# Transformer layer with window and memory attention, SSM and product-key experts

A Trainium2 kernel in raw Bass, and a series of changes to it. Each change is traced through the code, then its result is given.

The kernel handles 512 prompt rows and 32 sample rows as five row tiles, in stages that each own SBUF and PSUM tiles: `project`, `attend`, `ssm`, `mix`, `route` and `experts`. Inside a stage every engine has its own instruction stream, and semaphores carry the order: DMAs add 16, compute instructions add 1, and many dependent vector instructions go through a `Chain` on `s_v`. In `attend` the tensor engine forms four heads per unit in `ov` from transposed probabilities in `prT`. In `ssm` the kernel and output matmuls put four of the 32 groups into each of eight banks of `pp`, in the order `g = (n // 2) * 8 + 2 * m + n % 2`. In `route` the vector engine takes the top 16 per half key and compares two sets of 128 codes per row with the numbers 0 to 15 in `iota` to pick expert numbers.

## The inputs

The reference program's inputs, by name, type and shape:

~~~text
x_prompt: float32 [1, 512, 1024]
x_sample: float32 [8, 4, 1024]
state_ssm_re: float32 [1, 8, 32, 64]
state_ssm_im: float32 [1, 8, 32, 64]
cache_win_k: float32 [1, 8, 128, 2, 64]
cache_win_v: float32 [1, 8, 128, 2, 64]
cache_mem_k: float32 [1, 8, 256, 4, 64]
cache_mem_v: float32 [1, 8, 256, 4, 64]
mem_prompt: float32 [1, 256, 1024]
norm1_g: float32 [1, 1024]
w_in: float32 [1, 1024, 1280]
ssm_log_dt: float32 [1, 32, 64]
ssm_a_re: float32 [1, 32, 64]
ssm_a_im: float32 [1, 32, 64]
ssm_b_re: float32 [1, 32, 64, 16]
ssm_b_im: float32 [1, 32, 64, 16]
ssm_c_re: float32 [1, 32, 16, 64]
ssm_c_im: float32 [1, 32, 16, 64]
ssm_d: float32 [1, 32, 16]
w_glu: float32 [1, 512, 512]
b_glu: float32 [1, 512]
swa_q_norm: float32 [1, 64]
swa_k_norm: float32 [1, 64]
swa_sinks: float32 [1, 4]
mem_norm_g: float32 [1, 1024]
w_mem_kv: float32 [1, 1024, 512]
mem_q_norm: float32 [1, 64]
mem_k_norm: float32 [1, 64]
w_out: float32 [1, 1024, 1024]
norm2_g: float32 [1, 1024]
peer_wq: float32 [1, 1024, 2048]
peer_k1: float32 [1, 128, 128]
peer_k2: float32 [1, 128, 128]
peer_u: float32 [1, 16384, 1024]
peer_v: float32 [1, 16384, 1024]
~~~

## The kernel

This version passes the check below. Parts that the changes do not touch are left out, as marked.

~~~python
from contextlib import ExitStack
import numpy as np
import concourse.bass as bass
from concourse import mybir
from concourse.alu_op_type import AluOpType as ALU
ACT = mybir.ActivationFunctionType
AX = mybir.AxisListType
F32 = mybir.dt.float32
BF16 = mybir.dt.bfloat16
U32 = mybir.dt.uint32
P = 128
D = 1024
KD = D // P
SEQ, NSEQ, DSEQ = 512, 8, 4
NSMP = NSEQ * DSEQ
T = SEQ + NSMP
NT = 5
ROWS = [P, P, P, P, NSMP]
HD = 64
EPS = 1e-6
WIN = 128
MEM = 256
G, N, C = 32, 64, 16
GP = G // 2
CH = 8
NJ = SEQ // CH
COLS = NJ + NSEQ
ROWH, ROWK = 6, 10
ZW = 768
UW = 512
PH, PK, TOPK = 8, 128, 16
CAND = 80
BIG = 3.0e38
SLOTS = PH * TOPK
class Chain:
    def __init__(self, eng, sem):
        self.eng, self.sem, self.n = eng, sem, 0
# ... lines 38 to 46 left out
class Stage:
    def __init__(self, nc, name, side="left"):
        self.nc, self.name, self.side, self.ctx = nc, name, side, ExitStack()
# ... lines 50 to 54 left out
    def sb(self, name, shape, dt=F32):
        return self.ctx.enter_context(self.nc.sbuf_tensor(f"sb_{self.name}_{name}", shape, dt, side=self.side))
    def ps(self, name, shape, dt=F32):
        return self.ctx.enter_context(self.nc.psum_tensor(f"sb_{self.name}_{name}", shape, dt))
    def sem(self, name):
        return self.ctx.enter_context(self.nc.semaphore(f"sb_{self.name}_{name}"))
    def block(self):
        return self.nc.Block()
def project(nc, d, K):
    with Stage(nc, "proj") as S:
# ... lines 65 to 69 left out
        g1 = S.sb("g1", [P, 2, KD])
        gains = S.sb("gains", [P, ROWK + 4, HD])
        rope = S.sb("rope", [P, NT, 2, HD])
        square = S.sb("square", [P, 2, D])
        NJOB = NT + 2
# ... lines 75 to 77 left out
        u = S.sb("u", [P, 2, UW])
        sq = S.sb("sq", [P, ROWK, HD])
        hs = S.sb("hs", [P, ROWK])
        hr = S.sb("hr", [P, ROWK])
        rc = S.sb("rc", [P, ROWH, HD])
        rs = S.sb("rs", [P, ROWH, HD])
        zn = S.sb("zn", [P, NJOB, ROWK * HD])
        pz = [S.ps(f"pz{i}", [P, 3 * 512]) for i in range(2)]
        pt = S.ps("pt", [P, 2 * 512])
# ... lines 87 to 106 left out
        with S.block() as block:
            @block.sync
            def _(sp):
# ... lines 110 to 131 left out
                for m in range(2):
                    sp.dma_start(d["p_mem_k"][m * P:(m + 1) * P, :], zn[:, NT + m, 0:256]).then_inc(s_out, 16)
                    sp.dma_start(d["p_mem_v"][m * P:(m + 1) * P, :], K.mv[:, m, :]).then_inc(s_out, 16)
                for i in range(2):
                    sp.wait_ge(s_u[i], 16 * (3 - i))
                sp.wait_ge(s_out, 16 * (2 + 2 * NSEQ + 2 + 4))
            @block.gpsimd
            def _(pool):
                pool.dma_start(K.x[:, 0:4, :], d["x_tok"][0:SEQ, :].rearrange("(i p) n -> p i n", p=P)).then_inc(s_xtok, 16)
                pool.dma_start(K.x[0:NSMP, 4, :], d["x_tok"][SEQ:T, :]).then_inc(s_xtok, 16)
                pool.dma_start(mem_tok[:, :, :], d["mem_tok"]).then_inc(s_xtok, 16)
                pool.dma_start(K.ident[:, :], d["ident"]).then_inc(s_xtok, 16)
            @block.scalar
            def _(act):
# ... lines 146 to 166 left out
                for j in range(NJOB):
# ... lines 168 to 178 left out
                    else:
                        act.activation(K.mv[:, j - NT, :], pz[j % 2][:, 256:512], ACT.Copy, scale=rstd[:, j:j + 1])
                        act.activation(z[:, j % 2, 0:256], pz[j % 2][:, 0:256], ACT.Copy,
                                       scale=rstd[:, j:j + 1]).then_inc(s_z, 1)
                    nh = ROWK if j < NT else 4
                    act.wait_ge(s_hs, j + 1)
                    act.activation(hr[:r, :nh], hs[:r, :nh], ACT.Sqrt, bias=K.eps[:r, 0:1], scale=1.0 / HD).then_inc(s_hq, 1)
                    if j >= 1:
                        out_of_transposes(j - 1)
                out_of_transposes(NJOB - 1)
            @block.vector
            def _(dve):
                step = Chain(dve, s_v)
                dve.memset(ss[:, :], 1.0)
                dve.memset(K.eps[:, :], EPS).then_inc(s_init, 1)
                dve.wait_ge(s_small, 48)
                for k in range(KD):
                    dve.wait_ge(s_k[k], 32)
                    dve.tensor_scalar(xT[:, k, :], xT[:, k, :], g1[:, 0, k:k + 1], None, ALU.mult).then_inc(s_gain, 1)
                dve.wait_ge(s_std, 1)
                dve.reciprocal(rstd[:, :], rstd[:, :]).then_inc(s_rstd, 1)
                dve.wait_ge(s_m[0], 16)
                for k in range(KD):
                    dve.tensor_scalar(memT[:, k, :], memT[:, k, :], g1[:, 1, k:k + 1], None, ALU.mult).then_inc(s_gain, 1)
                for j in range(NJOB):
                    r = rows[j]
                    nh = ROWK if j < NT else 4
                    g0 = 0 if j < NT else ROWK
                    zj = z[:r, j % 2, 0:nh * HD].rearrange("p (h c) -> p h c", c=HD)
                    out = zn[:r, j, 0:nh * HD].rearrange("p (h c) -> p h c", c=HD)
                    dve.wait_ge(s_z, j + 1)
                    step(dve.tensor_tensor(sq[:r, :nh, :], zj, zj, ALU.mult))
                    dve.tensor_reduce(hs[:r, :nh], sq[:r, :nh, :], AX.X, ALU.add).then_inc(s_hs, 1)
                    dve.wait_ge(s_hq, j + 1)
                    step(dve.reciprocal(hr[:r, :nh], hr[:r, :nh]))
                    step(dve.tensor_tensor(out, zj, widen(hr[:r, :nh], 2, HD), ALU.mult))
                    last = dve.tensor_tensor(out, out, gains[:r, g0:g0 + nh, :], ALU.mult)
                    if j < NT:
                        step(last)
                        rot = out[:, 0:ROWH, :]
                        dve.tensor_tensor(rc[:r, :, :], rot, widen(rope[:r, j, 0, :], 1, ROWH), ALU.mult)
                        step(dve.tensor_tensor(rs[:r, :, :], rot, widen(rope[:r, j, 1, :], 1, ROWH), ALU.mult))
                        h = HD // 2
                        dve.tensor_tensor(rot[:, :, 0:h], rc[:r, :, 0:h], rs[:r, :, h:HD], ALU.subtract)
                        last = dve.tensor_tensor(rot[:, :, h:HD], rc[:r, :, h:HD], rs[:r, :, 0:h], ALU.add)
                    last.then_inc(s_zn, 1)
            @block.tensor
# ... lines 226 to 259 left out
def attend(nc, d, K):
    with Stage(nc, "att") as S:
# ... lines 262 to 293 left out
        NU = len(units)
# ... lines 295 to 307 left out
        with S.block() as block:
            @block.sync
            def _(sp):
                sp.dma_start(mask[:, :], d["mask"]).then_inc(s_in, 16)
                sp.dma_start(sinks[:, :], d["sinks"]).then_inc(s_in, 16)
                sp.dma_start(smask[:, :], d["smask"]).then_inc(s_in, 16)
                sp.dma_start(bmask[:, :], d["bmask"]).then_inc(s_in, 16)
                sp.dma_start(kcT[:, :, :], d["kcT"]).then_inc(s_cache, 16)
                sp.dma_start(vc[:, :, :], d["vc"]).then_inc(s_cache, 16)
                sp.dma_start(mcT[:, :, :, :], d["mcT"]).then_inc(s_cache, 16)
                sp.dma_start(mcv[:, :, :, :], d["mcv"]).then_inc(s_cache, 16)
            @block.tensor
            def _(pe):
                def scores(n):
# ... lines 322 to 329 left out
                    for h in range(4):
                        lo, hi = (h % 2) * HD, (h % 2) * HD + HD
                        slot = (h % 2) * 2 + h // 2
                        if kind == "win":
# ... lines 334 to 362 left out
                        pe.transpose(tp[:, 0:P], pr[:, n % 2, 0:P], K.ident[:, :])
                        mm = pe.transpose(tp[0:w - P, P:2 * P], pr[:, n % 2, P:w], K.ident[:, :])
                    mm.then_inc(s_tp, 1)
                def values(n):
                    kind, i = units[n]
                    pe.wait_ge(s_te, n + 1)
                    if n >= 2:
                        pe.wait_ge(s_oe, n - 1)
                    o = ov[:, n % 2, 0:256].rearrange("p (c q) -> p c q", c=2)
                    pT = prT[:, n % 2, :]
                    for h in range(4):
                        for m in range(2):
                            cols = slice((2 * h + m) * P, (2 * h + m + 1) * P)
                            if kind == "win":
                                kv, r = h // 2, h % 2
                                if i == 0 and m == 0:
                                    continue
                                mm = pe.matmul(o[r * HD:r * HD + HD, kv, :], K.v[:, i - 1 + m, kv * HD:kv * HD + HD],
                                               pT[:, cols], start=(m == 0 or i == 0), stop=(m == 1))
                            elif kind == "mem":
                                hp, c = h // 2, h % 2
                                x = c * 2 + hp
                                mm = pe.matmul(o[hp * HD:hp * HD + HD, c, :], K.mv[:, m, x * HD:x * HD + HD],
                                               pT[:, cols], start=(m == 0), stop=(m == 1))
                        if kind == "swin":
                            r, kv = h // 2, h % 2
                            dst = o[r * HD:r * HD + HD, kv, :]
                            pe.matmul(dst[:, 0:NSMP], K.v[0:NSMP, 4, kv * HD:kv * HD + HD],
                                      pT[0:NSMP, P + h * 32:P + h * 32 + 32], start=True, stop=False)
                            for b in range(NSEQ):
                                q = slice(b * DSEQ, (b + 1) * DSEQ)
                                mm = pe.matmul(dst[:, q], vc[:, b, kv * HD:kv * HD + HD],
                                               pT[:, h * 32 + b * DSEQ:h * 32 + (b + 1) * DSEQ],
                                               start=False, stop=(b == NSEQ - 1))
                        elif kind == "smem":
                            hp = h % 2
                            for b in range(NSEQ):
                                q = slice(b * DSEQ, (b + 1) * DSEQ)
                                for m in range(2):
                                    mm = pe.matmul(o[hp * HD:hp * HD + HD, h // 2, q], mcv[:, m, b, h * HD:h * HD + HD],
                                                   pT[:, m * P + h * 32 + b * DSEQ:m * P + h * 32 + (b + 1) * DSEQ],
                                                   start=(m == 0), stop=(m == 1))
                    mm.then_inc(s_ov, 1)
# ... lines 406 to 412 left out
            def _(dve):
                step = Chain(dve, s_v)
                dve.wait_ge(s_in, 64)
                SCALE = float(HD) ** -0.5
                def maxima(n):
# ... lines 418 to 429 left out
                    elif kind == "swin":
                        W = NSEQ * WIN
# ... lines 432 to 504 left out
def two_pi_parts():
    full = 2 * np.pi
    a = 6.28125
    b = float(np.floor((full - a) * 2 ** 20) / 2 ** 20)
    return a, b, float(np.float32(full - a - b))
def ssm(nc, d, K):
    with Stage(nc, "ssm") as S:
# ... lines 512 to 516 left out
        L = S.sb("L", [P, 3, CH + 1, GP])
        Lrev = S.sb("Lrev", [P, 2, CH, GP])
        bb = S.sb("bb", [P, 2, GP, C])
        Q = S.sb("Q", [P, 2, GP, CH + 1, C])
        tmp = S.sb("tmp", [P, 2, GP, CH + 1, C])
        W = S.sb("W", [P, 2, GP, CH, C])
        WT = S.sb("WT", [P, 2, GP, P])
        ZK = S.sb("ZK", [C, G, (CH - 1) * C + P])
        dI = S.sb("dI", [C, G, C])
        MT = S.sb("MT", [P, G, P])
        uch = S.sb("uch", [NJ + 2 * NSEQ, CH, UW])
        U = S.sb("U", [P, G, NJ + 2 * NSEQ])
        V = tmp[:, :, :, :, :].rearrange("p a g t c -> p (a g t c)")[:, 0:2 * GP * (NJ + 2 * NSEQ)]\
# ... lines 530 to 539 left out
        NC = NJ + 2 * NSEQ
        ug = K.y[:, :, :].rearrange("p t c -> p (t c)").rearrange("p (g x) -> p g x", g=G)
        pp = S.ps("pp", [P, 8, 512])
        s_ug = S.sem("chunks_grouped")
        s_in = S.sem("params_landed")
# ... lines 545 to 570 left out
        NB = 8
        UB = 6
        ub = [range(i, min(i + UB, G)) for i in range(0, G, UB)]
        VB = 3
        vb = [range(i, min(i + VB, GP)) for i in range(0, GP, VB)]
        with S.block() as block:
            @block.sync
            def _(sp):
                sp.dma_start(par[:, :, :], d["ssm_par"]).then_inc(s_in, 16)
                sp.dma_start(bc[:, :, :, :], d["ssm_bc"]).then_inc(s_in, 16)
                sp.dma_start(dsk[:, :], d["ssm_d"]).then_inc(s_in, 16)
                sp.dma_start(s0[:, :, :, :], d["ssm_s0"]).then_inc(s_in, 16)
                us = d["u_scratch"]
                sp.dma_start(uch[0:NJ, :, :], us[0:SEQ, :].rearrange("(j t) c -> j t c", t=CH)).then_inc(s_uch, 16)
                sp.wait_ge(s_uz, 1)
                smp = us[SEQ:T, :].rearrange("(b t) c -> b t c", t=DSEQ)
                sp.dma_start(uch[NJ:NJ + NSEQ, 0:DSEQ, :], smp).then_inc(s_uch, 16)
                sp.dma_start(uch[NJ + NSEQ:NC, DSEQ:CH, :], smp).then_inc(s_uch, 16)
                sp.wait_ge(s_z, 1)
                for t in range(CH):
                    o = (CH - 1 - t) * C
                    sp.dma_start(MT[t * C:(t + 1) * C, :, :], ZK[:, :, o:o + P]).then_inc(s_mt, 16)
                sp.wait_ge(s_scan, 1)
                sp.dma_start(d["p_ssm"], fin[:, :, :]).then_inc(s_out, 16)
                sp.wait_ge(s_sf, 1)
                sp.dma_start(d["s_ssm"], sfin[:, :, :, :]).then_inc(s_out, 16)
                sp.wait_ge(s_out, 32)
            @block.scalar
            def _(act):
                act.wait_ge(s_in, 64)
                act.activation(w[:, 0, :], par[:, 0, :], ACT.Exp).then_inc(s_a, 1)
                act.wait_ge(s_b, 1)
                act.activation(w[:, 3, :], w[:, 1, :], ACT.Exp).then_inc(s_a, 1)
                act.wait_ge(s_b, 2)
                act.activation(w[:, 6:8, :], w[:, 4:6, :], ACT.Sin).then_inc(s_a, 1)
                act.wait_ge(s_uch, 48)
                act.activation(ug.rearrange("p g (t c) -> p g t c", c=C), uch[:, :, :].rearrange("p t (g c) -> p g t c", c=C),
                               ACT.Copy).then_inc(s_ug, 1)
                for n, gs in enumerate(ub):
                    act.wait_ge(s_ut, n + 1)
                    k = len(gs)
                    act.activation(U[:, gs[0]:gs[0] + k, :], pp[:, n, 0:k * NC].rearrange("p (g j) -> p g j", j=NC),
                                   ACT.Copy).then_inc(s_ue, 1)
                for n in range(8):
                    act.wait_ge(s_wt, n + 1)
                    act.activation(WT[:, n // 4, (n % 4) * 4:(n % 4) * 4 + 4, :],
                                   pp[:, n, :].rearrange("p (g j) -> p g j", j=P), ACT.Copy).then_inc(s_we, 1)
                for n in range(8):
                    act.wait_ge(s_kt, n + 1)
                    act.activation(ZK[:, :, (CH - 1) * C:].rearrange("p (a m e) x -> p a e m x", m=4, e=2)[:, n // 2, n % 2, :, :], pp[0:C, n, :].rearrange("p (g j) -> p g j", j=P),
                                   ACT.Copy).then_inc(s_ke, 1)
                for n, gs in enumerate(vb):
                    act.wait_ge(s_vm, n + 1)
                    k = len(gs)
                    act.activation(V[:, :, gs[0]:gs[0] + k, :].rearrange("p r g j -> p g r j"),
                                   pp[:, n, 0:k * 2 * NC].rearrange("p (g r j) -> p g r j", r=2, j=NC),
                                   ACT.Copy).then_inc(s_ve, 1)
                for n in range(8):
                    act.wait_ge(s_ym, n + 1)
                    act.activation(K.y[0:COLS, :, :].rearrange("p t (a m e c) -> p a e m t c", m=4, e=2, c=C)[:, n // 2, n % 2, :, :, :],
                                   pp[0:COLS, n, :].rearrange("p (g t c) -> p g t c", t=CH, c=C), ACT.Gelu).then_inc(s_ye, 1)
            @block.vector
            def _(dve):
                step = Chain(dve, s_v)
                tt = dve.tensor_tensor
                dve.memset(ZK[:, :, 0:(CH - 1) * C], 0.0)
                dve.memset(L[:, 0, 0, :], 1.0)
                step(dve.memset(L[:, 1:3, 0, :], 0.0))
                dve.wait_ge(s_in, 64)
                dve.wait_ge(s_a, 1)
# ... lines 641 to 724 left out
                dve.wait_ge(s_ke, 8)
                k0 = ZK[:, :, (CH - 1) * C:CH * C]
                tt(k0, k0, dI[:, :, :], ALU.add).then_inc(s_z, 1)
                dve.wait_ge(s_ve, len(vb))
# ... lines 729 to 737 left out
            def _(pool):
                n = 0
                pool.memset(uch[NJ:NC, :, :], 0.0).then_inc(s_uz, 1)
                pool.wait_ge(s_in, 64)
                pool.wait_ge(s_wt, 8)
                pool.tensor_copy(SPv[:, :, :, NJ:COLS], s0[:, :, :, :])
                pool.memset(SPv[:, :, :, 0:1], 0.0).then_inc(s_g, 1)
                n += 1
                pool.wait_ge(s_A, 1)
                pool.wait_ge(s_ve, len(vb))
                for j in range(NJ):
                    pool.wait_ge(s_g, n)
                    pool.tensor_tensor(prod[:, :, :, :], A8[:, :, :, :], widen(SPv[:, :, :, j], 1, 2), ALU.mult).then_inc(s_g, 1)
                    n += 1
                    pool.wait_ge(s_g, n)
                    pool.tensor_tensor(part[:, :, :], prod[:, :, 0, :], prod[:, :, 1, :], ALU.add).then_inc(s_g, 1)
                    n += 1
                    pool.wait_ge(s_g, n)
                    dst = SPv[:, :, :, j + 1] if j + 1 < NJ else fin[:, :, :]
                    pool.tensor_tensor(dst, part[:, :, :], V[:, :, :, j], ALU.add).then_inc(s_g, 1)
                    n += 1
                pool.wait_ge(s_g, n)
                pool.engine_nop().then_inc(s_scan, 1)
            @block.tensor
            def _(pe):
                pe.wait_ge(s_ug, 1)
                for n, gs in enumerate(ub):
                    for m, g in enumerate(gs):
                        mm = pe.transpose(pp[:, n, m * NC:(m + 1) * NC], ug[:, g, :], K.ident[:NC, :NC])
                    mm.then_inc(s_ut, 1)
                pe.wait_ge(s_w, 1)
                for n in range(8):
                    if n < len(ub):
                        pe.wait_ge(s_ue, n + 1)
                    for m in range(4):
                        mm = pe.transpose(pp[:, n, m * P:(m + 1) * P],
                                          W[:, n // 4, (n % 4) * 4 + m, :, :].rearrange("p t c -> p (t c)"), K.ident[:, :])
                    mm.then_inc(s_wt, 1)
                pe.wait_ge(s_q, 1)
                for n in range(8):
                    pe.wait_ge(s_we, n + 1)
                    for m in range(4):
                        g = (n // 2) * 8 + 2 * m + n % 2
                        h = slice((g % 2) * N, (g % 2) * N + N)
                        for ri in range(2):
                            mm = pe.matmul(pp[0:C, n, m * P:(m + 1) * P], bb[h, ri, g // 2, :], Q[h, ri, g // 2, 0:CH, :],
                                           start=(ri == 0), stop=(ri == 1))
                    mm.then_inc(s_kt, 1)
                for n, gs in enumerate(vb):
                    pe.wait_ge(s_ke, n + 1)
                    for m, gp in enumerate(gs):
                        for e in range(2):
                            h = slice(e * N, e * N + N)
                            for ri in range(2):
                                mm = pe.matmul(pp[h, n, (m * 2 + ri) * NC:(m * 2 + ri + 1) * NC], WT[:, ri, gp, h],
                                               U[:, gp * 2 + e, :], start=True, stop=True)
                    mm.then_inc(s_vm, 1)
                pe.wait_ge(s_mt, 16 * CH)
                pe.wait_ge(s_scan, 1)
                for n in range(8):
# ... lines 798 to 800 left out
                    for m in range(4):
                        g = (n // 2) * 8 + 2 * m + n % 2
                        h = slice((g % 2) * N, (g % 2) * N + N)
                        o = pp[0:COLS, n, m * P:(m + 1) * P]
                        pe.matmul(o, U[:, g, 0:COLS], MT[:, g, :], start=True, stop=False)
                        for ri in range(2):
                            mm = pe.matmul(o, SPv[h, ri, g // 2, :], Q[h, ri, g // 2, 1:CH + 1, :], start=False, stop=(ri == 1))
                    mm.then_inc(s_ym, 1)
def mix(nc, d, K):
    with Stage(nc, "mix", "right") as S:
# ... lines 811 to 817 left out
        ss = S.sb("ss", [P, NT])
        pp = S.ps("pp", [P, 2, 2, 512])
        pq = S.ps("pq", [P, 4, 512])
        s_in = S.sem("glu_landed")
# ... lines 822 to 835 left out
        with S.block() as block:
            @block.sync
            def _(sp):
                sp.dma_start(wg[:, :, :], d["w_glu"]).then_inc(s_in, 16)
                sp.dma_start(bg[:, :], d["b_glu"]).then_inc(s_in, 16)
                sp.dma_start(g2[:, :], d["g2"]).then_inc(s_in, 16)
                sp.dma_start(wo[:, :, :], d["w_out"]).then_inc(s_wo, 16)
            @block.tensor
            def _(pe):
# ... lines 845 to 873 left out
                for i in range(NT):
# ... lines 875 to 877 left out
                    for k in range(KD):
                        for c in range(2):
                            mm = pe.matmul(pp[:r, i % 2, c, :], K.mixedT[:, k, i * P:i * P + r], wo[:, k, c * 512:(c + 1) * 512],
                                           start=(k == 0), stop=(k == KD - 1))
                    mm.then_inc(s_om, 1)
# ... lines 883 to 916 left out
            def _(dve):
                step = Chain(dve, s_v)
                for n in range(8):
                    co, th = n // 2, n % 2
                    dve.wait_ge(s_sg, n + 1)
                    prompt = K.mixedT[:, co, 0:SEQ].rearrange("p (j t) -> p t j", t=CH)[:, th * 4:(th + 1) * 4, :]
                    ins = dve.tensor_tensor(prompt, yT[:, co, th * 4:(th + 1) * 4, 0:NJ], sg[:, n % 2, :, 0:NJ], ALU.mult)
                    if th == 0:
                        smp = K.mixedT[:, co, SEQ:T].rearrange("p (b t) -> p t b", t=DSEQ)
                        ins = dve.tensor_tensor(smp, yT[:, co, 0:DSEQ, NJ:COLS], sg[:, n % 2, :, NJ:COLS], ALU.mult)
                    ins.then_inc(s_gl, 1)
                for i in range(NT):
                    r = ROWS[i]
                    dve.wait_ge(s_om, i + 1)
                    dve.tensor_tensor(K.x[:r, i, :], K.x[:r, i, :], pp[:r, i % 2, :, :].rearrange("p a b -> p (a b)"),
                                      ALU.add).then_inc(s_h, 1)
                    dve.wait_ge(s_std, i + 1)
                    step(dve.reciprocal(ss[:r, i:i + 1], ss[:r, i:i + 1]))
                    dve.scalar_tensor_tensor(K.xn[:r, i, :], K.x[:r, i, :], ss[:r, i:i + 1], g2[:r, :], ALU.mult,
                                             ALU.mult).then_inc(s_xn, 1)
def route(nc, d, K):
    with Stage(nc, "route") as S:
        wq = S.sb("wq", [P, KD, PH * 256])
        keys = S.sb("keys", [P, 2, PK])
        qT = S.sb("qT", [P, 2 * PH, T])
        iota = S.sb("iota", [P, TOPK], BF16)
        NH2 = 2 * PH
        val = S.sb("val", [P, NH2, TOPK])
        idx = S.sb("idx", [P, NH2, TOPK], U32)
        idxb = S.sb("idxb", [P, NH2, TOPK], BF16)
        left = S.sb("left", [P, 4, PK])
        cand = S.sb("cand", [P, PH, CAND])
        cleft = S.sb("cleft", [P, 4, CAND])
        top = S.sb("top", [P, PH, TOPK])
        pos = S.sb("pos", [P, SLOTS], U32)
        t32 = S.sb("t32", [P, SLOTS], U32)
        f = S.sb("f", [P, 5, SLOTS])
        rcb = S.sb("rcb", [P, 2, SLOTS], BF16)
        hot = S.sb("hot", [P, SLOTS, TOPK], BF16)
        pick = S.sb("pick", [P, SLOTS, TOPK], BF16)
        ex = S.sb("ex", [P, PH, TOPK])
        dn = S.sb("dn", [P, PH])
        pq = S.ps("pq", [P, 2, 512])
        pqs = S.ps("pqs", [P, 2, 512])
        psc = S.ps("psc", [P, 4, 512])
        s_wq = [S.sem(f"wq{k}_landed") for k in range(4)]
        s_keys = S.sem("keys_landed")
        s_qm = S.sem("queries_summed")
        s_qe = S.sem("queries_out")
        s_sc = S.sem("scores")
        s_sr = S.sem("scores_read")
        s_e = S.sem("exps")
        s_d = S.sem("differences")
        s_v = S.sem("dve_chain")
        with S.block() as block:
            @block.sync
            def _(sp):
                sp.dma_start(keys[:, :, :], d["keys"]).then_inc(s_keys, 16)
                sp.dma_start(iota[:, :], d["iota"]).then_inc(s_keys, 16)
                for q in range(4):
                    sp.dma_start(wq[:, :, q * 512:(q + 1) * 512], d["wq"][:, :, q * 512:(q + 1) * 512]).then_inc(s_wq[q], 16)
            @block.tensor
            def _(pe):
                for m in range(NH2):
                    if m % 4 == 0:
                        pe.wait_ge(s_wq[m // 4], 16)
                    if m >= 2:
                        pe.wait_ge(s_qe, m - 1)
                    for k in range(KD):
                        pe.matmul(pq[:, m % 2, :], wq[:, k, m * P:(m + 1) * P], K.xnT[:, k, 0:SEQ], start=(k == 0), stop=(k == KD - 1))
                        mm = pe.matmul(pqs[:, m % 2, 0:NSMP], wq[:, k, m * P:(m + 1) * P], K.xnT[:, k, SEQ:T],
                                       start=(k == 0), stop=(k == KD - 1))
                    mm.then_inc(s_qm, 1)
                pe.wait_ge(s_keys, 32)
                pe.wait_ge(s_qe, NH2)
                for i in range(NT):
                    r = ROWS[i]
                    for b in range(4):
                        n = i * 4 + b
                        if n >= 4:
                            pe.wait_ge(s_sr, n - 3)
                        for m in range(4):
                            hh = b * 4 + m
                            mm = pe.matmul(psc[:r, b, m * P:(m + 1) * P], qT[:, hh, i * P:i * P + r], keys[:, hh % 2, :],
                                           start=True, stop=True)
                        mm.then_inc(s_sc, 1)
            @block.scalar
            def _(act):
                for m in range(NH2):
                    act.wait_ge(s_qm, m + 1)
                    act.activation(qT[:, m, 0:SEQ], pq[:, m % 2, :], ACT.Copy)
                    act.activation(qT[:, m, SEQ:T], pqs[:, m % 2, 0:NSMP], ACT.Copy).then_inc(s_qe, 1)
                for i in range(NT):
                    r = ROWS[i]
                    act.wait_ge(s_d, i + 1)
                    act.activation(ex[:r, :, :], ex[:r, :, :], ACT.Exp).then_inc(s_e, 1)
            @block.vector
            def _(dve):
                step = Chain(dve, s_v)
                tt, ts = dve.tensor_tensor, dve.tensor_scalar
                dve.wait_ge(s_keys, 32)
                for i in range(NT):
                    r = ROWS[i]
                    for b in range(4):
                        n = i * 4 + b
                        dve.wait_ge(s_sc, n + 1)
                        hh = [b * 4 + m for m in range(4)]
                        sc = [psc[:r, b, m * P:(m + 1) * P] for m in range(4)]
                        for m in range(4):
                            ins = dve.max(val[:r, hh[m], 0:8], sc[m])
                        step(ins)
                        for m in range(4):
                            dve.max_index(idx[:r, hh[m], 0:8], val[:r, hh[m], 0:8], sc[m])
                            ins = dve.match_replace(left[:r, m, :], val[:r, hh[m], 0:8], sc[m], -BIG)
                        ins.then_inc(s_sr, 1)
                        dve.wait_ge(s_sr, n + 1)
                        for m in range(4):
                            ins = dve.max(val[:r, hh[m], 8:16], left[:r, m, :])
                        step(ins)
                        for m in range(4):
                            ins = dve.max_index(idx[:r, hh[m], 8:16], val[:r, hh[m], 8:16], left[:r, m, :])
                        step(ins)
# ... lines 1039 to 1044 left out
                    step(dve.tensor_copy(idxb[:r, :, :], idx[:r, :, :]))
                    p8 = pos[:r, :].rearrange("p (h k) -> p h k", k=TOPK)
                    for b in range(2):
                        hs = range(b * 4, b * 4 + 4)
# ... lines 1049 to 1060 left out
                        step(ins)
                    tt(ex[:r, :, :], top[:r, :, :], top[:r, :, 0:1].broadcast_to([r, PH, TOPK]), ALU.subtract).then_inc(s_d, 1)
                    F = [f[:r, n, :] for n in range(5)]
                    dve.tensor_copy(F[0], pos[:r, :])
# ... lines 1065 to 1075 left out
                    for e in range(2):
                        step(tt(hot[:r, :, :], widen(rcb[:r, e, :], 2, TOPK), widen(iota[:r, :], 1, SLOTS), ALU.is_equal))
                        step(tt(pick[:r, :, :].rearrange("p (h k) j -> p h k j", k=TOPK),
                                hot[:r, :, :].rearrange("p (h k) j -> p h k j", k=TOPK),
                                widen(ib[:, :, e, :], 2, TOPK), ALU.mult))
                        step(dve.tensor_reduce(F[e], pick[:r, :, :], AX.X, ALU.add))
                    dve.scalar_tensor_tensor(K.expert[:r, i, :], F[0], float(PK), F[1], ALU.mult, ALU.add)
                    dve.wait_ge(s_e, i + 1)
                    step(dve.tensor_reduce(dn[:r, :], ex[:r, :, :], AX.X, ALU.add))
                    step(dve.reciprocal(dn[:r, :], dn[:r, :]))
                    step(tt(K.gate[:r, i, :].rearrange("p (h k) -> p h k", k=TOPK), ex[:r, :, :], widen(dn[:r, :], 2, TOPK), ALU.mult))
def experts(nc, d, K):
    with Stage(nc, "peer") as S:
        RU, RV = 8, 16
        GRP = TOPK
        steps = [(i, s) for i in range(4) for s in range(SLOTS)] + [(4, s) for s in range(SLOTS // 4)]
        NS = len(steps)
        NG = NS // GRP
        U = S.sb("U", [P, RU, D])
        V = S.sb("V", [P, RV, D])
# ... lines 1096 to 1117 left out
        with S.block() as block:
            @block.sync
            def _(sp):
                sp.dma_start(ident4[:, :], d["ident4"]).then_inc(s_in, 16)
                for q in range(4):
                    t = slice(q * NSMP, (q + 1) * NSMP)
                    c = slice(q * (SLOTS // 4), (q + 1) * (SLOTS // 4))
                    sp.dma_start(xs[t, :], K.xn[0:NSMP, 4, :]).then_inc(s_in, 16)
                    sp.dma_start(es[t, :], K.expert[0:NSMP, 4, c]).then_inc(s_in, 16)
                    sp.dma_start(gs[t, :], K.gate[0:NSMP, 4, c]).then_inc(s_in, 16)
                for i in range(4):
                    sp.wait_ge(s_y, i + 1)
                    sp.dma_start(d["y_p"][i * P:(i + 1) * P, :], K.x[:, i, :]).then_inc(s_out, 16)
                sp.wait_ge(s_y, 5)
                sp.dma_start(d["y_s"], K.x[0:NSMP, 4, :]).then_inc(s_out, 16)
                sp.wait_ge(s_out, 80)
            @block.gpsimd
            def _(pool):
                LAG = GRP // 2
                def rows(n):
                    i, s = steps[n]
                    return K.expert[:, i, s:s + 1] if i < 4 else es[:, s:s + 1]
                pool.wait_ge(s_in, 16 * 13)
                for n in range(NS + LAG):
                    if n < NS:
                        if n >= RU:
                            pool.wait_ge(s_dot, n - RU + 1)
                        pool.indirect_dma_start(U[:, n % RU, :], None, d["peer_u"],
                                                bass.IndirectOffsetOnAxis(ap=rows(n), axis=0)).then_inc(s_u[n % RU], 16)
                    m = n - LAG
                    if m >= 0:
                        if m >= RV:
                            pool.wait_ge(s_mm, m - RV + 1)
                        pool.indirect_dma_start(V[:, m % RV, :], None, d["peer_v"],
                                                bass.IndirectOffsetOnAxis(ap=rows(m), axis=0)).then_inc(s_vv[m % RV], 16)
# ... lines 1153 to 1185 left out
            def _(act):
                for g in range(NG):
                    act.wait_ge(s_dot, GRP * (g + 1))
                    if g >= 2:
                        act.wait_ge(s_wt, g - 1)
                    act.activation(ga[:, g % 2, :], a[:, g % 2, :], ACT.Gelu).then_inc(s_ga, 1)
                    act.wait_ge(s_wt, g + 1)
                    for k in range(GRP):
                        n = g * GRP + k
                        if n >= 4:
                            act.wait_ge(s_mm, n - 3)
                        i = steps[n][0]
                        dst, src = (dg[:, n % 4, :], K.ident[:, :]) if i < 4 else (dg[:, n % 4, 0:NSMP], ident4[:, :])
                        act.activation(dst, src, ACT.Copy, scale=wt[:, g % 2, k:k + 1]).then_inc(s_dg, 1)
            @block.tensor
            def _(pe):
                for n in range(NS):
                    i, s = steps[n]
                    r = ROWS[i]
                    pe.wait_ge(s_dg, n + 1)
                    pe.wait_ge(s_vv[n % RV], 16 * (n // RV + 1))
                    if s == 0 and i >= 2:
                        pe.wait_ge(s_y, i - 1)
                    end = s == (SLOTS if i < 4 else SLOTS // 4) - 1
                    for c in range(2):
                        mm = pe.matmul(acc[:r, i % 2, c, :], dg[:, n % 4, 0:r], V[:, n % RV, c * 512:(c + 1) * 512],
                                       start=(s == 0), stop=end)
                    mm.then_inc(s_mm, 1)
class Kept:
    pass
def build(nc, d):
    K = Kept()
    with Stage(nc, "kept") as S:
# ... lines 1219 to 1221 left out
        with Stage(nc, "mixing", "right") as M:
            K.mixedT = M.sb("mixedT", [P, KD, T])
            with Stage(nc, "heads", "right") as H:
                K.qkT = H.sb("qkT", [P, 5, T])
                K.v = H.sb("v", [P, NT, 128])
                K.mkT = H.sb("mkT", [P, 2, MEM])
                K.mv = H.sb("mv", [P, 2, 256])
                project(nc, d, K)
                attend(nc, d, K)
# ... lines 1231 to 1235 left out
            R = Stage(nc, "routing").__enter__()
# ... lines 1237 to 1241 left out
def constants():
    half = HD // 2
    inv = (10000.0 ** (-np.arange(half, dtype=np.float32) / half)).astype(np.float32)
    pos = np.concatenate([np.arange(SEQ), np.tile(2048 + np.arange(DSEQ), NSEQ)]).astype(np.float32)
    ang = pos[:, None] * inv[None, :]
    rope = np.zeros((P, NT, 2, HD), np.float32)
    for i in range(NT):
        a = ang[i * P:i * P + ROWS[i]]
        rope[:ROWS[i], i, 0] = np.concatenate([np.cos(a), np.cos(a)], 1)
        rope[:ROWS[i], i, 1] = np.concatenate([np.sin(a), np.sin(a)], 1)
    q, k = np.arange(P)[:, None], np.arange(256)[None, :] - 128
    mask = np.where((q - k >= 0) & (q - k < WIN), 0.0, -BIG).astype(np.float32)
    row = np.arange(P) % NSMP
    rb, rq = (row // DSEQ)[:, None], (row % DSEQ)[:, None]
    kb, kw = np.arange(NSEQ * WIN)[None, :] // WIN, np.arange(NSEQ * WIN)[None, :] % WIN
    old = np.where((rb == kb) & (kw > rq), 0.0, -BIG)
    nb, ns = np.arange(NSMP)[None, :] // DSEQ, np.arange(NSMP)[None, :] % DSEQ
    new = np.where((rb == nb) & (ns <= rq), 0.0, -BIG)
    return {
        "rope": rope,
        "mask": mask,
        "smask": np.concatenate([old, new], 1).astype(np.float32),
        "bmask": np.where(rb == np.arange(NSEQ)[None, :], 0.0, -BIG).astype(np.float32),
        "ident": np.eye(P, dtype=np.float32),
        "ident4": np.tile(np.eye(NSMP, dtype=np.float32), (4, 1)),
    }
def layouts(i):
    import ml_dtypes
    A = {k: np.asarray(v) for k, v in i.items()}
    def chunked(w):
        return w.reshape(w.shape[0] // P, P, -1).transpose(1, 0, 2)
    x = np.concatenate([A["x_prompt"].reshape(SEQ, D), A["x_sample"].reshape(NSMP, D)])
    mem = A["mem_prompt"].reshape(MEM, D)
    w = A["w_in"][0]
    q = w[:, 512:768].reshape(D, 2, 2, HD).transpose(0, 2, 1, 3).reshape(D, 256)
    w = np.concatenate([w[:, :512], q, w[:, 768:896], w[:, 1024:1280], w[:, 896:1024]], 1)
    pair = lambda a: a.reshape(GP, 2, N).transpose(1, 2, 0).reshape(P, GP)
    pairc = lambda a: a.reshape(GP, 2, N, C).transpose(1, 2, 0, 3).reshape(P, GP, C)
    pairs = lambda a: a.reshape(NSEQ, GP, 2, N).transpose(2, 3, 1, 0).reshape(P, GP, NSEQ)
    cT = lambda a: a[0].transpose(0, 2, 1)
    sink = A["swa_sinks"][0].reshape(2, 2).T.reshape(4)
    ck, cv = A["cache_win_k"][0], A["cache_win_v"][0]
    mk, mv = A["cache_mem_k"][0], A["cache_mem_v"][0]
    gains = np.concatenate([np.tile(A["swa_q_norm"], (4, 1)), np.tile(A["swa_k_norm"], (2, 1)),
                            np.tile(A["mem_q_norm"], (4, 1)), np.tile(A["mem_k_norm"], (4, 1))])
    out = {
        "x_tok": x,
        "xT": chunked(x.T),
        "memT": chunked(mem.T),
        "mem_tok": mem.reshape(2, P, D).transpose(1, 0, 2),
        "w_in": chunked(w),
        "w_mem": chunked(A["w_mem_kv"][0]),
        "g1T": np.stack([A["norm1_g"][0].reshape(KD, P).T, A["mem_norm_g"][0].reshape(KD, P).T], 1),
        "gains": np.broadcast_to(gains, (P,) + gains.shape),
        "sinks": np.concatenate([np.broadcast_to(A["swa_sinks"][0], (P, 4)), np.repeat(sink, NSMP)[:, None]], 1),
        "cache_k": ck.reshape(NSEQ, WIN, 128),
        "cache_v": cv.reshape(NSEQ, WIN, 128),
        "kcT": ck.transpose(2, 3, 0, 1).reshape(P, NSEQ, WIN),
        "vc": cv.transpose(1, 0, 2, 3).reshape(P, NSEQ, 128),
        "mcT": mk.reshape(NSEQ, MEM, 2, 2, HD).transpose(3, 4, 2, 0, 1).reshape(P, 2, NSEQ, MEM),
        "mcv": mv.reshape(NSEQ, 2, P, 256).transpose(2, 1, 0, 3),
        "ssm_par": np.stack([pair(A["ssm_log_dt"][0]), pair(A["ssm_a_re"][0]), pair(A["ssm_a_im"][0])], 1),
        "ssm_bc": np.stack([pairc(A["ssm_b_re"][0]), pairc(A["ssm_b_im"][0]), pairc(cT(A["ssm_c_re"])),
                            pairc(cT(A["ssm_c_im"]))], 1),
        "ssm_d": A["ssm_d"][0].T,
        "ssm_s0": np.stack([pairs(A["state_ssm_re"][0]), pairs(A["state_ssm_im"][0])], 1),
        "w_glu": chunked(A["w_glu"][0]),
        "b_glu": A["b_glu"][0].reshape(4, P).T,
        "w_out": chunked(A["w_out"][0]),
        "g2": np.broadcast_to(A["norm2_g"][0], (P, D)),
        "wq": chunked(A["peer_wq"][0]),
        "keys": np.stack([A["peer_k1"][0].T, A["peer_k2"][0].T], 1),
        "peer_u": A["peer_u"][0],
        "peer_v": A["peer_v"][0],
    }
    out.update(constants())
    out["iota"] = np.tile(np.arange(TOPK), (P, 1)).astype(ml_dtypes.bfloat16)
    return {k: np.ascontiguousarray(v) for k, v in out.items()}
OUTS = {
    "y_p": (SEQ, D), "y_s": (NSMP, D), "p_ssm": (P, 2, GP), "s_ssm": (P, 2, GP, NSEQ),
    "p_win_k": (WIN, 128), "p_win_v": (WIN, 128), "p_mem_k": (MEM, 256), "p_mem_v": (MEM, 256),
    "s_win_k": (NSEQ, WIN, 128), "s_win_v": (NSEQ, WIN, 128),
}
def program(nc, arrays):
    d = {k: nc.dram_tensor(k, v.shape, mybir.dt.from_np(v.dtype), kind="ExternalInput").ap() for k, v in arrays.items()}
    for k, shape in OUTS.items():
        d[k] = nc.dram_tensor("out_" + k, shape, F32, kind="ExternalOutput").ap()
    d["u_scratch"] = nc.dram_tensor("u_scratch", (T, UW), F32, kind="Internal").ap()
    build(nc, d)
def returned(r):
    ps, ss = r["p_ssm"], r["s_ssm"]
    back = lambda a: a.reshape(2, N, GP).transpose(2, 0, 1).reshape(1, 1, G, N)
    backs = lambda a: a.reshape(2, N, GP, NSEQ).transpose(3, 2, 0, 1).reshape(1, NSEQ, G, N)
    return (r["y_p"].reshape(1, SEQ, D), r["y_s"].reshape(NSEQ, DSEQ, D),
            back(ps[:, 0]), back(ps[:, 1]),
            r["p_win_k"].reshape(1, 1, WIN, 2, HD), r["p_win_v"].reshape(1, 1, WIN, 2, HD),
            r["p_mem_k"].reshape(1, 1, MEM, 4, HD), r["p_mem_v"].reshape(1, 1, MEM, 4, HD),
            backs(ss[:, 0]), backs(ss[:, 1]),
            r["s_win_k"].reshape(1, NSEQ, WIN, 2, HD), r["s_win_v"].reshape(1, NSEQ, WIN, 2, HD))
def kernel(**inputs):
    import concourse.bacc as bacc
    from concourse.bass_utils import run_bass_kernel_spmd
    nc = bacc.Bacc("TRN2", target_bir_lowering=False, num_devices=1)
    arrays = layouts(inputs)
# ... lines 1346 to 1349 left out
~~~

## The check

Each version is built for the chip and then run in the instruction-level simulator with its race detector on. The run must end, and the outputs must be finite and agree with the reference within bounds. A version can fail by a data race (a PSUM bank conflict among them), a semaphore race, a deadlock, NaN or inf, wrong values, a read of memory that it has not written, or a refusal by the build. The simulator fills memory that was never written with NaN and refuses most reads of bytes that still belong to an earlier tile.

## Change 1, to the kernel above

~~~diff
--- before.py
+++ after.py
@@ -940,6 +940,7 @@
         keys = S.sb("keys", [P, 2, PK])
         qT = S.sb("qT", [P, 2 * PH, T])
         iota = S.sb("iota", [P, TOPK], BF16)
+        iotaf = S.sb("iotaf", [P, TOPK])
         NH2 = 2 * PH
         val = S.sb("val", [P, NH2, TOPK])
         idx = S.sb("idx", [P, NH2, TOPK], U32)
@@ -972,7 +973,7 @@
             @block.sync
             def _(sp):
                 sp.dma_start(keys[:, :, :], d["keys"]).then_inc(s_keys, 16)
-                sp.dma_start(iota[:, :], d["iota"]).then_inc(s_keys, 16)
+                sp.dma_start(iotaf[:, :], d["iota"]).then_inc(s_keys, 16)
                 for q in range(4):
                     sp.dma_start(wq[:, :, q * 512:(q + 1) * 512], d["wq"][:, :, q * 512:(q + 1) * 512]).then_inc(s_wq[q], 16)
             @block.tensor
@@ -1262,11 +1263,11 @@
         "mask": mask,
         "smask": np.concatenate([old, new], 1).astype(np.float32),
         "bmask": np.where(rb == np.arange(NSEQ)[None, :], 0.0, -BIG).astype(np.float32),
+        "iota": np.tile(np.arange(TOPK, dtype=np.float32), (P, 1)),
         "ident": np.eye(P, dtype=np.float32),
         "ident4": np.tile(np.eye(NSMP, dtype=np.float32), (4, 1)),
     }
 def layouts(i):
-    import ml_dtypes
     A = {k: np.asarray(v) for k, v in i.items()}
     def chunked(w):
         return w.reshape(w.shape[0] // P, P, -1).transpose(1, 0, 2)
@@ -1315,7 +1316,6 @@
         "peer_v": A["peer_v"][0],
     }
     out.update(constants())
-    out["iota"] = np.tile(np.arange(TOPK), (P, 1)).astype(ml_dtypes.bfloat16)
     return {k: np.ascontiguousarray(v) for k, v in out.items()}
 OUTS = {
     "y_p": (SEQ, D), "y_s": (NSMP, D), "p_ssm": (P, 2, GP), "s_ssm": (P, 2, GP, NSEQ),
~~~

The change makes the "iota" input a float32 array from `constants` and points its DMA in `route` at a new float32 tile `iotaf`. Two things are to be checked: whether the dtype of `d["iota"]` matches that of `iotaf`, and whether `iota` has been written before the `ALU.is_equal` comparison that fills `hot` reads it.

`constants` returns "iota" as a float32 array of 128 × 16, and `out.update(constants())` puts it into `out`. The line that replaced it by a bf16 array is deleted, together with the import that served it. `program` takes the DRAM dtype from the array, so `d["iota"]` is float32, and `iotaf` has the default `F32` of `sb`. The DMA moves 64 bytes into each partition with no cast.

The destination of that DMA used to be `iota`. It is now `iotaf`, and the diff adds no other write of `iota`. The semaphore does not notice: `keys` and `iotaf` still raise `s_keys` to 32, so `dve.wait_ge(s_keys, 32)` opens and row tile `i = 0` runs with `r = 128`.

At `e = 0` the comparison takes `widen(iota[:r, :], 1, SLOTS)`, 16 bf16 elements in 128 partitions whose bytes this stage has not written. That read is refused. On a chip `rcb` would be compared with leftover bytes and the expert numbers would be wrong.

Verdict: it reads memory that it has not written, or goes out of bounds.

Result: the version read memory that it had not written, or went out of bounds.

~~~text
RuntimeError: Attempt to read data for sbuf tensor sb_route_iota (id: 86) accessed memory that's potentially conflicting with
  - sb_mix_wo (line 56, 
~~~

## Change 2, to the kernel above

~~~diff
--- before.py
+++ after.py
@@ -380,9 +380,8 @@
                                 mm = pe.matmul(o[r * HD:r * HD + HD, kv, :], K.v[:, i - 1 + m, kv * HD:kv * HD + HD],
                                                pT[:, cols], start=(m == 0 or i == 0), stop=(m == 1))
                             elif kind == "mem":
-                                hp, c = h // 2, h % 2
-                                x = c * 2 + hp
-                                mm = pe.matmul(o[hp * HD:hp * HD + HD, c, :], K.mv[:, m, x * HD:x * HD + HD],
+                                hp = h % 2
+                                mm = pe.matmul(o[hp * HD:hp * HD + HD, h // 2, :], K.mv[:, m, h * HD:h * HD + HD],
                                                pT[:, cols], start=(m == 0), stop=(m == 1))
                         if kind == "swin":
                             r, kv = h // 2, h % 2
~~~

The change rewrites the "mem" branch of `values` so that loop index `h` selects the value columns of `K.mv` directly, with output half `h % 2` and column block `h // 2`. Two things are to be checked: whether `pT[:, cols]` at index `h` holds the probabilities of the head whose values are read, and whether each head's `start`/`stop` group in `ov` keeps its partial sum intact.

The removed lines pair `pT[:, cols]` at index `h` with value head `x = c * 2 + hp`, which is `(h % 2) * 2 + h // 2`: heads 0, 2, 1, 3 for `h` = 0 to 3. `scores` computes `slot` by the same formula, ahead of its test of `kind`. The kernel with that pairing agrees with the reference, so column block 1 holds the probabilities of head 2 and block 2 those of head 1. The new line leaves `cols` alone and reads `K.mv[:, m, h * HD:h * HD + HD]`, heads 0, 1, 2, 3. At `h = 1` head 2's probabilities weigh head 1's values, and at `h = 2` the reverse. Each product goes to its value head's old place, half `h % 2` and block `h // 2`, so the place does not undo the mismatch.

Each `h` issues `m = 0` with `start=True` and then `m = 1`, with no matmul between. The Trainium skill's PSUM page states that a group's first matmul clears written bits, not data, so finished heads keep their sums.

Two of the four prompt memory heads are therefore wrong, and `y_p` with them.

Verdict: it gives wrong values.

Result: the version gave wrong values.

~~~text
output 0 (1, 512, 1024): relative error 3.446e-01 (under 2e-2 is asked for); farthest at (0, 326, 791): 1.947317123413086 for -0.459017276763916
output 1 (8, 4, 1024): relative error 1.654e-06 (under 2e-2 is asked for); farthest at (5, 1, 37): 0.8196116089820862 for 0.819624662399292
output 2 (1, 1, 32, 64): relative error 2.324e-05 (under 2e-2 is asked for); farthest at (0, 0, 21, 44): 0.04773024469614029 for 0.0477229505777359
output 3 (1, 1, 32, 64): relative error 2.329e-05 (under 2e-2 is asked for); farthest at (0, 0, 6, 53): -0.025317713618278503 for -0.025324080139398575
output 4 (1, 1, 128, 2, 64): relative error 1.270e-06 (under 2e-2 is asked for); farthest at (0, 0, 60, 1, 11): 2.3697710037231445 for 2.3697855472564697
[cut]
~~~

## Change 3, to the kernel above

~~~diff
--- before.py
+++ after.py
@@ -940,6 +940,7 @@
         keys = S.sb("keys", [P, 2, PK])
         qT = S.sb("qT", [P, 2 * PH, T])
         iota = S.sb("iota", [P, TOPK], BF16)
+        iotaf = S.sb("iotaf", [P, TOPK])
         NH2 = 2 * PH
         val = S.sb("val", [P, NH2, TOPK])
         idx = S.sb("idx", [P, NH2, TOPK], U32)
@@ -972,7 +973,7 @@
             @block.sync
             def _(sp):
                 sp.dma_start(keys[:, :, :], d["keys"]).then_inc(s_keys, 16)
-                sp.dma_start(iota[:, :], d["iota"]).then_inc(s_keys, 16)
+                sp.dma_start(iotaf[:, :], d["iota"]).then_inc(s_keys, 16)
                 for q in range(4):
                     sp.dma_start(wq[:, :, q * 512:(q + 1) * 512], d["wq"][:, :, q * 512:(q + 1) * 512]).then_inc(s_wq[q], 16)
             @block.tensor
@@ -1015,6 +1016,7 @@
                 step = Chain(dve, s_v)
                 tt, ts = dve.tensor_tensor, dve.tensor_scalar
                 dve.wait_ge(s_keys, 32)
+                step(dve.tensor_copy(iota[:, :], iotaf[:, :]))
                 for i in range(NT):
                     r = ROWS[i]
                     for b in range(4):
@@ -1262,11 +1264,11 @@
         "mask": mask,
         "smask": np.concatenate([old, new], 1).astype(np.float32),
         "bmask": np.where(rb == np.arange(NSEQ)[None, :], 0.0, -BIG).astype(np.float32),
+        "iota": np.tile(np.arange(TOPK, dtype=np.float32), (P, 1)),
         "ident": np.eye(P, dtype=np.float32),
         "ident4": np.tile(np.eye(NSMP, dtype=np.float32), (4, 1)),
     }
 def layouts(i):
-    import ml_dtypes
     A = {k: np.asarray(v) for k, v in i.items()}
     def chunked(w):
         return w.reshape(w.shape[0] // P, P, -1).transpose(1, 0, 2)
@@ -1315,7 +1317,6 @@
         "peer_v": A["peer_v"][0],
     }
     out.update(constants())
-    out["iota"] = np.tile(np.arange(TOPK), (P, 1)).astype(ml_dtypes.bfloat16)
     return {k: np.ascontiguousarray(v) for k, v in out.items()}
 OUTS = {
     "y_p": (SEQ, D), "y_s": (NSMP, D), "p_ssm": (P, 2, GP), "s_ssm": (P, 2, GP, NSEQ),
~~~

The change supplies "iota" as float32 from `constants`, loads it into a new tile `iotaf`, and has the vector engine copy it into the bf16 tile `iota` before the routing loop. Two things are to be checked: whether the wait on `s_keys` covers the DMA into `iotaf` before the `tensor_copy` reads it, and whether every read of `iota` is ordered after that copy.

`s_keys` receives 16 from the DMA into `keys` and 16 from the DMA into `iotaf`. The Trainium skill's page "DMA: Bandwidth & Descriptors" states that only a transfer's full 16 means all its data landed, so 32 needs both transfers complete. `dve.wait_ge(s_keys, 32)` stands directly before the `tensor_copy`. `out.update(constants())` supplies a float32 array and the bf16 assignment is gone, so source and tile `iotaf` agree in dtype, and all 128 × 16 elements are written before they are read.

The copy fills all of `iota[:, :]` and stands before `for i in range(NT):`, while the `ALU.is_equal` line stands inside that loop on the same engine. It is wrapped in `step`, the same chain on `s_v` that separates the write of `hot` from its read for `pick`. The four `b` rounds put at least 80 vector instructions between copy and first comparison; the skill's page "VectorE: DVE Perf Modes" states that a semaphore or one intervening vector instruction removes a stale read.

The numbers 0 to 15 are exact in bf16, so `hot` gets the same comparisons.

Verdict: it passes the check.

Result: the version passed the check.

## Change 4, to the kernel above

~~~diff
--- before.py
+++ after.py
@@ -380,9 +380,8 @@
                                 mm = pe.matmul(o[r * HD:r * HD + HD, kv, :], K.v[:, i - 1 + m, kv * HD:kv * HD + HD],
                                                pT[:, cols], start=(m == 0 or i == 0), stop=(m == 1))
                             elif kind == "mem":
-                                hp, c = h // 2, h % 2
-                                x = c * 2 + hp
-                                mm = pe.matmul(o[hp * HD:hp * HD + HD, c, :], K.mv[:, m, x * HD:x * HD + HD],
+                                hp = h % 2
+                                mm = pe.matmul(o[hp * HD:hp * HD + HD, h // 2, :], K.mv[:, m, h * HD:h * HD + HD],
                                                pT[:, cols], start=(m == 0), stop=(m == 1))
                         if kind == "swin":
                             r, kv = h // 2, h % 2
@@ -617,7 +616,7 @@
                                    pp[:, n, :].rearrange("p (g j) -> p g j", j=P), ACT.Copy).then_inc(s_we, 1)
                 for n in range(8):
                     act.wait_ge(s_kt, n + 1)
-                    act.activation(ZK[:, :, (CH - 1) * C:].rearrange("p (a m e) x -> p a e m x", m=4, e=2)[:, n // 2, n % 2, :, :], pp[0:C, n, :].rearrange("p (g j) -> p g j", j=P),
+                    act.activation(ZK[:, n * 4:n * 4 + 4, (CH - 1) * C:], pp[0:C, n, :].rearrange("p (g j) -> p g j", j=P),
                                    ACT.Copy).then_inc(s_ke, 1)
                 for n, gs in enumerate(vb):
                     act.wait_ge(s_vm, n + 1)
~~~

The change indexes the "mem" heads of `values` directly by `h`, and evacuates bank `n` of `pp` into four consecutive groups of `ZK`. Two things are to be checked: whether `pT[:, cols]` at each `h` belongs to the head whose `K.mv` columns are read, and whether the groups `g` that the tensor engine puts in bank `n` are the `ZK` groups written from it.

The removed "mem" lines read value head `x = c * 2 + hp` for column block `h`: heads 0, 2, 1, 3. The kernel with that pairing agrees with the reference, so block 1 of `pT` holds head 2's probabilities and block 2 head 1's. The new line reads heads 0, 1, 2, 3 with `cols` unchanged, so heads 1 and 2 of the prompt's memory attention weigh each other's values.

The tensor engine puts group `g = (n // 2) * 8 + 2 * m + n % 2` at position `m` of bank `n`: bank 0 holds 0, 2, 4, 6 and bank 1 holds 1, 3, 5, 7. The new evacuation writes bank `n` to `ZK[:, n * 4:n * 4 + 4, (CH - 1) * C:]`, so bank 0 goes to 0 to 3 and bank 1 to 4 to 7. Only the first and last of each eight groups match; 24 of 32 hold another group's kernel. The DMAs carry `ZK` into `MT`, and `pe.matmul(o, U[:, g, 0:COLS], MT[:, g, :], start=True, stop=False)` uses the true `g`.

Neither fault stops the run, and outputs are compared after it. The first spoils `y_p`; the second spoils all 72 rows of `K.y`, hence `y_p` and `y_s`.

Verdict: it gives wrong values.

Result: the version gave wrong values.

~~~text
output 0 (1, 512, 1024): relative error 3.455e-01 (under 2e-2 is asked for); farthest at (0, 326, 791): 2.0093507766723633 for -0.45901617407798767
output 1 (8, 4, 1024): relative error 3.969e-02 (under 2e-2 is asked for); farthest at (7, 2, 646): 1.6386696100234985 for 1.398963451385498
output 2 (1, 1, 32, 64): relative error 2.323e-05 (under 2e-2 is asked for); farthest at (0, 0, 21, 44): 0.04773024469614029 for 0.04772296920418739
output 3 (1, 1, 32, 64): relative error 2.328e-05 (under 2e-2 is asked for); farthest at (0, 0, 6, 53): -0.025317713618278503 for -0.025324106216430664
output 4 (1, 1, 128, 2, 64): relative error 5.426e-06 (under 2e-2 is asked for); farthest at (0, 0, 8, 1, 1): -0.1932031512260437 for -0.1932845115661621
[cut]
~~~
